# A change to a kernel

A Trainium2 kernel in Tile. Each change is traced through the code before it is run; then its result is given, and at the end why.

## The inputs

From the reference program:

~~~python
D_MODEL = 1024
BATCH = 1
SEQ = 256
DEPTH = 1
N_HEADS = 8
HEAD_DIM = 128
ATTN_WIDTH = N_HEADS * HEAD_DIM
CONV_WIDTH = 1024
CONV_K = 3
MOBA_BLOCK = 256
MOBA_TOPK = 3
Q_CHUNK = 8
N_BUCKETS = 32
MAX_DISTANCE = 128
EPS = 1e-6
IN_WIDTHS = (ATTN_WIDTH, ATTN_WIDTH, ATTN_WIDTH, ATTN_WIDTH,
             CONV_WIDTH, CONV_WIDTH, CONV_WIDTH, CONV_WIDTH,
             D_MODEL, D_MODEL)
IN_COLS = sum(IN_WIDTHS)
IN_OFFSETS = tuple(int(o) for o in np.cumsum(IN_WIDTHS)[:-1])
kernel_name = "moba_shortconv_gated_hybrid_layer"
_drawn_inputs = setup_inputs
def setup_inputs(seed: int = 0) -> dict:
    key = jax.random.key(seed)
    ks = jax.random.split(key, 13)
    nrm = jax.random.normal
    f32 = jnp.float32
    return {
        "x": nrm(ks[0], (BATCH, SEQ, D_MODEL), f32),
        "c": nrm(ks[1], (BATCH, D_MODEL), f32),
        "norm_g": 1.0 + 0.05 * nrm(ks[2], (DEPTH, D_MODEL), f32),
        "w_ada": 0.5 * D_MODEL ** -0.5 * nrm(ks[3], (DEPTH, D_MODEL, 3 * D_MODEL), f32),
        "b_ada": 0.1 * nrm(ks[4], (DEPTH, 3 * D_MODEL), f32),
        "w_in": D_MODEL ** -0.5 * nrm(ks[5], (DEPTH, D_MODEL, IN_COLS), f32),
        "conv_w": CONV_K ** -0.5 * nrm(ks[6], (DEPTH, CONV_K, CONV_WIDTH), f32),
        "w_o_attn": ATTN_WIDTH ** -0.5 * nrm(ks[7], (DEPTH, ATTN_WIDTH, D_MODEL), f32),
        "w_o_conv": CONV_WIDTH ** -0.5 * nrm(ks[8], (DEPTH, CONV_WIDTH, D_MODEL), f32),
        "w_out": D_MODEL ** -0.5 * nrm(ks[9], (DEPTH, D_MODEL, D_MODEL), f32),
        "rel_bias": 0.5 * nrm(ks[10], (N_BUCKETS, N_HEADS), f32),
        "final_g": 1.0 + 0.05 * nrm(ks[11], (D_MODEL,), f32),
    }
def setup_inputs(seed=0):
    import zlib
    import numpy as np
    out = dict(_drawn_inputs(seed))
    spreads = {}
    factors = {'norm_g': 3.329, 'rel_bias': 4.818}
    for name, (base, spread) in spreads.items():
        noise = np.random.default_rng([zlib.crc32(name.encode()), seed]).standard_normal(out[name].shape)
        drawn = base * np.exp(spread * noise) if base else spread * noise
        out[name] = __import__('jax').numpy.asarray(drawn.astype(out[name].dtype))
    for name, factor in factors.items():
        out[name] = (out[name] * factor).astype(out[name].dtype)
    return out
~~~

## The kernel

This version passes the check below. Parts that the changes do not touch are left out, as marked.

~~~python
import math
from contextlib import ExitStack
import numpy as np
import concourse.bass as bass
import concourse.tile as tile
from concourse import mybir
from concourse.masks import make_identity
from concourse._compat import with_exitstack
F32 = mybir.dt.float32
F32R = mybir.dt.float32r
AF = mybir.ActivationFunctionType
ALU = mybir.AluOpType
PSUM = bass.MemoryType.PSUM
P = 128
D = 1024
S = 256
NH = 8
KT = D // P
NT = 16
EPS = 1e-6
NEG = -1.0e30
BLK = {n: i * D for i, n in enumerate(("q", "k", "v", "ga", "cb", "cc", "cx", "gc", "ma", "mc"))}
WARM = 6
WARM2 = 3
HALF = 8
AHEAD = 3
EARLY = 2
CUTS = (384, 704, D)
UNITS = ([("ada", i) for i in range(KT)] + [("gate", i) for i in range(4)]
         + [("v", n, kh) for n in range(2) for kh in range(2)]
         + [(b, j) for b in ("cc", "cx", "cb", "ga", "gc") for j in range(4)]
         + [(b, n, kh) for b in ("ma", "mc", "oa", "oc", "wo") for n in range(2) for kh in range(2)])
UNIT = {key: i for i, key in enumerate(UNITS)}
@with_exitstack
def layer_kernel(ctx: ExitStack, tc, x, c, vec, wp_all, slab_all, onehot, final_g, out):
    nc = tc.nc
    x, out = x[0], out[0]
    const = ctx.enter_context(tc.tile_pool(name="const", bufs=1))
    big = ctx.enter_context(tc.tile_pool(name="big", bufs=1))
    wp = ctx.enter_context(tc.tile_pool(name="wp", bufs=3))
    tp = ctx.enter_context(tc.tile_pool(name="tp", bufs=2))
    ps = ctx.enter_context(tc.tile_pool(name="ps", bufs=1, space=PSUM))
    RAW_BUFS = 5
    ring, turn = list(range(8)), [0]
    def bank(name, at=None):
        if at is None:
            at = ring[turn[0] % len(ring)]
            turn[0] += 1
        return ps.tile([P, 512], F32, tag=f"b{at}", name=name)
    def raw_tile(shape, name):
        return wp.tile(shape, F32, tag="raw", name=name, bufs=RAW_BUFS)
    def load(key, name):
        t = raw_tile([P, 2048], name)
        nc.sync.dma_start(t, wp_all[UNIT[key]])
        return t
    def split(raw, shape, name, n=1, pin=lambda i: i):
        hi = wp.tile(shape, F32R, tag="hi", name=name + "h")
        lo = wp.tile(shape, F32R, tag="lo", name=name + "l")
        w = shape[1] // n
        for i in range(n):
            s = slice(i * w, (i + 1) * w)
            pin(nc.scalar.activation(hi[:, s], raw[:, s], AF.Copy))
            pin(nc.vector.tensor_sub(lo[:, s], raw[:, s], hi[:, s].bitcast(F32)))
        return hi, lo
    pin = tc.keep_in_program_order
    H = big.tile([P, KT, 512], F32R, tag="H", name="H")
    QK = big.tile([P, 2 * NH, S], F32, tag="QK", name="QK")
    V = big.tile([P, 2, D], F32, tag="V", name="V")
    xx = big.tile([P, 4, D], F32, tag="GA", name="xx")
    xnT = big.tile([P, KT, S], F32, tag="BI", name="xnT")
    wide = big.tile([P, 2 * D], F32, tag="W2", name="wide")
    csb, cs = wide[:, 0:D], wide[:, D:D + P]
    oneh, rv = wide[0:32, D + P:D + 4 * P + NH], wide[0:NH, D + 4 * P + NH:D + 7 * P + NH]
    crows = const.tile([KT, P], F32, name="crows")
    vecs = const.tile([56, P], F32, name="vecs")
    ident = const.tile([P, P], F32, name="ident")
    ones = const.tile([P, P], F32, name="ones")
    mhalf = const.tile([P, 1], F32, name="mhalf")
    vT = const.tile([P, 56], F32, name="vT")
    scs = const.tile([P, KT, 2], F32, name="scs")
    half = const.tile([P, 2], F32, name="half")
    msc = const.tile([P, KT], F32, name="msc")
    gcol = const.tile([P, KT], F32, name="gcol")
    adas, slabs, hfs, his, los = {}, {}, {}, {}, {}
    def load_ada(i, parts=range(2)):
        if i not in adas:
            adas[i] = big.tile([P, 2048], F32, tag=("AT", "YB", "V")[i % 3], name=f"ada{i}")
        unit = wp_all[UNIT["ada", i]]
        for s in parts:
            src = bass.AP(tensor=unit.tensor, offset=unit.offset + s * P * D, ap=[[D, P], [1, D]])
            pin(nc.sync.dma_start(adas[i][:, s * D:(s + 1) * D], src))
    def load_slab(i, h):
        if h == 0:
            slabs[i] = raw_tile([P, NT * P], f"slab{i}")
        cols = slice(HALF * P, NT * P) if h else slice(0, HALF * P)
        pin(nc.sync.dma_start(slabs[i][:, cols], slab_all[(2 * i + h) * P:(2 * i + h + 1) * P, :]))
    def load_ktile(i):
        load_slab(i, 0)
        if i + 1 < KT:
            load_ada(i + 1, range(1 if i == EARLY else 2))
        load_slab(i, 1)
        if i == EARLY:
            load_ada(i + 1, [1])
# ... lines 104 to 121 left out
    warmup = const.tile([P, 1], F32, name="warmup")
    pin(nc.scalar.activation(warmup, mhalf, AF.Sigmoid))
    wt = bank("wt")
    def warm(n):
        for _ in range(n):
            pin(nc.tensor.matmul(wt[:, 0:P], ones, ones, start=True, stop=True))
    def inv_rms(ms, name):
        r = tp.tile([P, 1], F32, tag="rs", name=name)
        pin(nc.gpsimd.tensor_tensor(r, ms, mhalf, op=ALU.pow))
        return r
    def bias(i, s):
        return msc[:, i:i + 1] if s else vT[:, 8 + 2 * i:9 + 2 * i]
    def first_dots(a):
        for s in range(2):
            src = adas[0][:, a * D + s * 512:a * D + (s + 1) * 512]
            pin(nc.vector.tensor_tensor_reduce(src, src, pc[a], vT[:, 0:1] if s else 1.0,
                                               half[:, s:s + 1] if a else bias(0, s), ALU.mult, ALU.add,
                                               scs[:, 0, s:s + 1] if a else half[:, s:s + 1]))
    def wide_dot(i, parts=range(2)):
        for s in parts:
            src = adas[i][:, s * D:(s + 1) * D]
            pin(nc.vector.tensor_tensor_reduce(src, src, csb, vT[:, i:i + 1] if s else 1.0, bias(i, s),
                                               ALU.mult, ALU.add, scs[:, i, s:s + 1]))
    def modulated(i, dst):
        pin(nc.scalar.activation(dst, xnT[:, i, :], AF.Identity, scale=scs[:, i, 1:2], bias=scs[:, i, 0:1]))
    def full_h(i):
        hfs[i] = tp.tile([P, S], F32, tag="low", name=f"hf{i}", bufs=4)
        modulated(i, hfs[i])
    def high_h(i):
        modulated(i, H[:, i, 0:S])
    def low_h(i):
        pin(nc.vector.tensor_sub(H[:, i, S:2 * S], hfs[i], H[:, i, 0:S].bitcast(F32)))
    def span(h):
        return range(h * HALF, (h + 1) * HALF)
    def split_slab(i, h):
        if i not in his:
            his[i] = wp.tile([P, NT * P], F32R, tag="hi", name=f"slab{i}h")
            los[i] = wp.tile([P, NT * P], F32R, tag="lo", name=f"slab{i}l")
        js = span(h)
        cols = slice(js[0] * P, (js[-1] + 1) * P)
        pin(nc.scalar.activation(his[i][:, cols], slabs[i][:, cols], AF.Copy))
    def low_slab(i, h, n=1):
        js = span(h)
        w = len(js) * P // n
        for c0 in range(js[0] * P, (js[-1] + 1) * P, w):
            cols = slice(c0, c0 + w)
            pin(nc.vector.tensor_sub(los[i][:, cols], slabs[i][:, cols], his[i][:, cols].bitcast(F32)))
    def passes(i, acc, order):
        for w, x, js, last in order:
            for j in js:
                pin(nc.tensor.matmul(acc[j // 2][:, (j % 2) * S:(j % 2 + 1) * S], w[i][:, j * P:(j + 1) * P], x,
                                     start=(i == 0 and j // 2 not in opened), stop=(i == KT - 1 and last == 1),
                                     skip_group_check=True))
                opened.add(j // 2)
    def xn_trans(t, k):
        c0 = (k % 2) * S + t * P
        pin(nc.tensor.transpose(px[k // 2][:, c0:c0 + P], xx[:, t, k * P:(k + 1) * P], ident))
    ss = tp.tile([P, 2], F32, name="ss")
# ... lines 180 to 183 left out
    def broadcast(n):
        for k in range(4 * n, 4 * n + 4):
            col = ident[:, k:k + 1]
            row = bass.AP(tensor=col.tensor, offset=col.offset, ap=[col.ap[0], [0, P]])
            pin(nc.tensor.matmul(pc[n][:, (k % 4) * P:(k % 4 + 1) * P], row, cs, start=True, stop=True))
    def csb_part(n):
        pin(nc.vector.tensor_copy(csb[:, n * 512:(n + 1) * 512], pc[n]))
    def xn_pair(g):
        return xnT[:, 2 * g:2 * g + 2, :].rearrange("p a b -> p (a b)")
# ... lines 193 to 205 left out
    r0 = inv_rms(ss[:, 0:1], "r0")
    pin(nc.scalar.activation(flat[:, 2 * D + 1:3 * D + 2], flat[:, D:2 * D + 1], AF.Square, scale=D ** -0.5,
                             accum_out=ss[:, 1:2]))
    r1 = inv_rms(ss[:, 1:2], "r1")
    quarters = [slice(q * S, (q + 1) * S) for q in range(4)]
    for cols in quarters[0:2]:
        pin(nc.scalar.activation(xx[:, 1, cols], xx[:, 1, cols], AF.Copy, scale=r1))
    pin(nc.gpsimd.tensor_scalar_mul(xx[:, 1, quarters[2]], xx[:, 1, quarters[2]], r1))
    first_dots(0)
    pin(nc.vector.tensor_scalar_mul(xx[:, 0, :], xx[:, 0, :], r0))
# ... lines 216 to 219 left out
    def xn_group(g, t):
        for k in range(2 * g, 2 * g + 2):
            xn_trans(t, k)
    for g in range(4):
        xn_group(g, 0)
    warm(WARM2)
    for g in range(4):
        xn_group(g, 1)
    hfs[0] = tp.tile([P, S], F32, tag="low", name="hf0", bufs=4)
    pin(nc.scalar.activation(hfs[0], px[0][:, 0:S], AF.Identity, scale=scs[:, 0, 1:2], bias=scs[:, 0, 0:1]))
    pin(nc.scalar.activation(H[:, 0, 0:S], hfs[0], AF.Copy))
    pin(nc.scalar.activation(xnT[:, 1, :], px[0][:, S:], AF.Copy))
    pin(nc.scalar.activation(rv[:, 127:], pb[:, 127:], AF.Copy))
    low_h(0)
    split_slab(0, 1)
    acc = [bank(f"acc{j}") for j in range(4)]
    opened = set()
    pin(nc.vector.tensor_copy(xn_pair(1), px[1]))
    for g in (2, 3):
        pin(nc.scalar.activation(xn_pair(g), px[g], AF.Copy))
    acc += [bank(f"acc{j}") for j in range(4, 8)]
    rvd = tc.dram_tile([NH, 3 * P], F32, name="rvd")
    pin(nc.gpsimd.dma_start(rvd, rv))
    for i in range(KT):
        if i + AHEAD < KT:
            load_ktile(i + AHEAD)
        if i:
            split_slab(i, 1)
        if i == EARLY:
            wide_dot(i + 1, [0])
            low_slab(i, 1)
            wide_dot(i + 1, [1])
        else:
            if i + 1 < KT:
                wide_dot(i + 1)
            low_slab(i, 1)
        a, b = span(0), span(1)
        hh, hl = H[:, i, 0:S], H[:, i, S:2 * S]
        order = ((his, hh, a, 0), (los, hh, a, 0), (his, hl, a, 1)) if i else ((slabs, hfs[0], a, 0),)
        passes(i, acc, order + ((his, hh, b, 0), (his, hl, b, 0), (los, hh, b, 1)))
        if i + 2 < KT:
# ... lines 261 to 265 left out
        elif i + 1 < KT:
# ... lines 267 to 270 left out
            low_h(i + 1)
    def evac(j, on_vector):
        h = 2 * j % NH
        dst = QK.rearrange("p (h w) s -> p h w s", w=2)[:, h:h + 2, 2 * j // NH, :]
        src = acc[j].rearrange("p (a b) -> p a b", a=2)
        scale = float(P) ** -0.5 if 2 * j < NH else 1.0
        if not on_vector:
            pin(nc.scalar.activation(dst, src, AF.Copy, scale=scale))
        elif 2 * j < NH:
            pin(nc.vector.tensor_scalar_mul(dst, src, scale))
        else:
            pin(nc.vector.tensor_copy(dst, src))
    def vsplit(kh):
        raw = load(("v", 0, kh), f"wv0{kh}").rearrange("p (k n) -> p k n", k=4)
        return split(raw, [P, 4, 512], f"v0{kh}", 2, pin)
    v0 = []
    for j in range(NT // 2):
        if j < 2:
            evac(j, j == 0)
            v0.append(vsplit(j))
        else:
            evac(j, j % 2 == 1)
    BI = big.tile([P, NH, 256], F32, tag="BI", name="BI")
    nc.scalar.dma_start(BI, bass.AP(tensor=rvd.tensor, offset=rvd.offset, ap=[[1, P], [3 * P, NH], [1, 256]]))
    def fold(a, dst, name):
        low = tp.tile([P, S], F32, tag="low", name="low" + name, bufs=4)
        nc.scalar.activation(low, a[:, S:], AF.Copy)
        nc.vector.tensor_add(dst, a[:, 0:S], low)
    def tmp(tag, name, bufs=2):
        return tp.tile([P, 2, S], F32, tag=tag, name=name, bufs=bufs)
    def unit(key, rhs, dst):
        name = f"{key[0]}{key[1]}"
        raw = load(key, "w" + name).rearrange("p (k n) -> p k n", k=KT)
        hi, lo = split(raw, [P, KT, 256], name)
        for t in range(2):
            a = bank(f"a{name}{t}")
            cols = slice(t * P, (t + 1) * P)
            for k in range(KT):
                nc.tensor.matmul(a, hi[:, k, cols], rhs[:, k, :], start=(k == 0), stop=False)
            for k in range(KT):
                nc.tensor.matmul(a[:, S:], lo[:, k, cols], rhs[:, k, 0:S], start=False, stop=(k == KT - 1))
            fold(a, dst[:, t, :], f"{name}{t}")
        return dst
    def put(src, dst, j, pin=lambda i: i):
        pin(nc.scalar.activation(dst[:, 2 * j:2 * j + 2, 0:S], src, AF.Copy))
        pin(nc.vector.tensor_sub(dst[:, 2 * j:2 * j + 2, S:], src, dst[:, 2 * j:2 * j + 2, 0:S].bitcast(F32)))
    def rows_mm(a, xs, t, hi, lo, k0, cols, first, last):
        for k4 in range(4):
            k = k0 + k4
            xh = xs[:, k, t * P:(t + 1) * P]
            xl = xs[:, k, S + t * P:S + (t + 1) * P]
            nc.tensor.matmul(a, xh, hi[:, k4, cols], start=(first and k4 == 0), stop=False, skip_group_check=True)
            nc.tensor.matmul(a, xh, lo[:, k4, cols], start=False, stop=False, skip_group_check=True)
            nc.tensor.matmul(a, xl, hi[:, k4, cols], start=False, stop=(last and k4 == 3), skip_group_check=True)
    def rows_half(blk, n, xs, ready=None):
        a = [bank(f"a{blk}{n}{t}") for t in range(2)]
        for kh in range(2):
            if ready:
                hi, lo = ready[kh]
            else:
                raw = load((blk, n, kh), f"w{blk}{n}{kh}").rearrange("p (k n) -> p k n", k=4)
                hi, lo = split(raw, [P, 4, 512], f"{blk}{n}{kh}")
            for t in range(2):
                rows_mm(a[t], xs, t, hi, lo, 4 * kh, slice(0, 512), kh == 0, kh == 1)
        return a
    for n in range(2):
        av = rows_half("v", n, H, None if n else v0)
        for t in range(2):
            nc.scalar.activation(V[:, t, 512 * n:512 * (n + 1)], av[t], AF.Copy)
    def gate_part(i):
        t = load(("gate", i), f"gate{i}")
        for b in range(2):
            src = t[:, b * D:(b + 1) * D]
            d = 2 * i + b
            nc.vector.tensor_tensor_reduce(src, src, csb, 1.0, vT[:, 24 + d:25 + d], ALU.mult, ALU.add, gcol[:, d:d + 1])
    AT = big.tile([P, NH, S], F32, tag="AT", name="AT")
    softmax, weights = {}, {}
    AX = big.tile([P, 3, 1536], F32R, tag="GA", name="AX")
    def hi_lo(i, c0, w, a):
        return [AX[:, i, c0 + s * a * w:c0 + (s + 1) * a * w].rearrange("p (a w) -> p a w", a=a) for s in range(2)]
    def put_halves(dst, src):
        hi, lo = dst
        nc.scalar.activation(hi, src, AF.Copy)
        nc.vector.tensor_sub(lo, src, hi.bitcast(F32))
    def heads_of(i):
        return range(2 * i, 2 * i + 2)
    def att_prep(i):
        qk = QK.rearrange("p (h a) b -> p h (a b)", a=2)[:, 2 * i:2 * i + 2, P:]
        put_halves(hi_lo(i % 2, 0, 3 * P, 2), qk)
    def att_scores(i):
        his, los = hi_lo(i % 2, 0, 3 * P, 2)
        pS = [bank(f"pS{h}") for h in heads_of(i)]
        for a, h in zip(pS, heads_of(i)):
            nc.tensor.matmul(a[:, 0:P], QK[:, 2 * h, 0:P], QK[:, 2 * h + 1, 0:P], start=True, stop=True)
        for g in range(2):
            (qh, kh), (ql, kl) = ((t[:, g, 0:P], t[:, g, P:]) for t in (his, los))
            for j, (q, k) in enumerate(((qh, kh), (qh, kl), (ql, kh))):
                nc.tensor.matmul(pS[g][:, P:384], q, k, start=(j == 0), stop=(j == 2))
        E = tp.tile([P, 2, 384], F32, tag="L", name=f"L{i}", bufs=1)
        mx = tp.tile([P, 12], F32, tag="mx", name=f"mx{i}")
        rr = tp.tile([P, 4], F32, tag="rr", name=f"rr{i}")
        blocks = [(g, 2 * g + b, slice(b * P, P + 2 * b * P)) for g in range(2) for b in range(2)]
        for g, j, cols in blocks:
            rows = BI[:, 2 * i + g, 0:cols.stop - cols.start][:, ::-1]
            nc.vector.tensor_tensor_reduce(E[:, g, cols], pS[g][:, cols], rows, 1.0, -3.0e38, ALU.add, ALU.max,
                                           mx[:, j:j + 1])
        nc.vector.tensor_scalar_mul(mx[:, 4:8], mx[:, 0:4], -1.0)
# ... lines 378 to 384 left out
    def att_trans(i):
        put_halves(hi_lo(2, 0, S, 1), V[:, 0:1, 2 * i * P:2 * (i + 1) * P])
        ET = tp.tile([P, 2, P], F32, tag="ET", name=f"ET{i}", bufs=1)
        pT = [bank(f"pT{h}") for h in heads_of(i)]
        for g in range(2):
            for b in range(3):
                cols = slice(b * P, (b + 1) * P)
                nc.tensor.transpose(pT[g][:, cols], softmax[i][:, g, cols], ident)
        his, los = hi_lo(2, 2 * S, S, 2)
        for g in range(2):
            put_halves((his[:, g], los[:, g]), pT[g][:, 0:S])
            nc.scalar.activation(ET[:, g], pT[g][:, S:384], AF.Copy)
        weights[i] = ET
    def att_out(i):
        pO = bank(f"pO{i}")
        (vh, vl), (eh, el) = hi_lo(2, 0, S, 1), hi_lo(2, 2 * S, S, 2)
        for g in range(2):
            cols = slice(g * P, (g + 1) * P)
            for j, (v, e) in enumerate(((vh, eh), (vh, el), (vl, eh))):
                pin(nc.tensor.matmul(pO[:, g * S:(g + 1) * S], v[:, 0, cols], e[:, g], start=(g == j == 0),
                                     stop=False, skip_group_check=True))
        for g, h in enumerate(heads_of(i)):
            pin(nc.tensor.matmul(pO[:, g * S + P:(g + 1) * S], V[:, 1, h * P:(h + 1) * P], weights[i][:, g],
                                 start=False, stop=(g == 1), skip_group_check=True))
        nc.scalar.activation(AT[:, 2 * i:2 * i + 2, :].rearrange("p a b -> p (a b)"), pO, AF.Copy)
    YB = big.tile([P, KT, S], F32, tag="YB", name="YB")
    slots = [[] for _ in range(14)]
    for i in range(NH // 2):
        slots[max(3 * i - 2, 0)].append((att_prep, i))
        slots[3 * i].append((att_scores, i))
        slots[3 * i + 3].append((att_trans, i))
        slots[13 if 2 * i + 2 == NH else 3 * i + 6].append((att_out, i))
    def run_slot(i):
        for f, h in slots[i]:
            f(h)
    n = 0
    for j in range(4):
        cc = unit(("cc", j), H, tmp("cc", f"cc{j}"))
        run_slot(n)
        n += 1
        cx = unit(("cx", j), H, tmp("cx", f"cx{j}"))
        run_slot(n)
        nc.vector.tensor_mul(cc, cc, cx)
        y = tmp("y", f"y{j}")
        for t in range(2):
            i = 2 * j + t
            nc.scalar.activation(y[:, t, :], cc[:, t, :], AF.Copy, scale=vT[:, 48 + i:49 + i])
            nc.vector.scalar_tensor_tensor(y[:, t, 1:], cc[:, t, 0:S - 1], vT[:, 40 + i:41 + i], y[:, t, 1:],
                                           op0=ALU.mult, op1=ALU.add)
            nc.vector.scalar_tensor_tensor(y[:, t, 2:], cc[:, t, 0:S - 2], vT[:, 32 + i:33 + i], y[:, t, 2:],
                                           op0=ALU.mult, op1=ALU.add)
        n += 1
        gate_part(j)
        cb = unit(("cb", j), H, tmp("cx", f"cb{j}"))
        nc.vector.tensor_mul(YB[:, 2 * j:2 * j + 2, :], cb, y)
        run_slot(n)
        n += 1
    GA = big.tile([P, KT, 512], F32R, tag="GA", name="GA")
    GC = big.tile([P, KT, 512], F32R, tag="QK", name="GC")
    def gated(blk, src, dst, j):
        g = unit((blk, j), H, tmp("cc", f"{blk}{j}"))
        sg = tmp("y", f"s{blk}{j}")
        nc.scalar.activation(sg, g, AF.Silu)
        nc.vector.tensor_mul(sg, sg, src[:, 2 * j:2 * j + 2, :])
        put(sg, dst, j)
    def rows_tile(blk, n, kh, xs, a):
        raw = load((blk, n, kh), f"w{blk}{n}{kh}").rearrange("p (k n) -> p k n", k=4)
        hi, lo = split(raw, [P, 4, 512], f"{blk}{n}{kh}")
        for t in range(2):
            rows_mm(a[t], xs, t, hi, lo, 4 * kh, slice(0, 512), kh == 0, kh == 1)
    def pair(blk, n):
        return [bank(f"a{blk}{n}{t}") for t in range(2)]
    def add_on(t, key):
        pin(nc.gpsimd.dma_start(t, wp_all[UNIT[key]], accum_op=ALU.add))
    def combos(x, name, tags):
        f = raw_tile([P, 2048], "f" + name).rearrange("p (k n) -> p k n", k=KT)
        nc.vector.tensor_add(f, x[:, :, 0:S].bitcast(F32), x[:, :, S:].bitcast(F32))
        out = {}
        def quarter(t, kh):
            return f[:, 4 * kh:4 * kh + 4, t * P:(t + 1) * P]
        def combo(i, op, a, b, tag):
            v = tp.tile([P, 4, P], F32, tag=tag, name=f"v{name}{i}", bufs=2)
            op(v, a, b)
            dst = homes[i // 3][:, i % 2]
            nc.scalar.activation(dst[:, :, 0:P], v, AF.Copy)
            nc.vector.tensor_sub(dst[:, :, P:], v, dst[:, :, 0:P].bitcast(F32))
            out[i] = dst
            return v
        homes = [big.tile([P, 2, 4, S], F32R, tag=tag, name=f"sx{name}{tag}") for tag in tags]
        v1 = combo(1, nc.vector.tensor_sub, quarter(1, 0), quarter(1, 1), "cx")
        combo(0, nc.vector.tensor_sub, quarter(0, 0), quarter(1, 0), "cc")
        v2 = combo(3, nc.vector.tensor_sub, v1, quarter(0, 0), "y")
        combo(4, nc.vector.tensor_add, v2, quarter(0, 1), "cx")
        return {3: out[0], 1: out[1], 2: out[3], 4: out[4]}
    class Seven:
        def __init__(self, blk, x, sink, home):
            self.blk, self.x, self.sink, self.home = blk, x, sink, home
        def key(self, r, c):
            return (self.blk, c - 1, r - 1)
        def begin(self):
            self.sum = big.tile([P, 2048], F32, tag=self.home, name=self.blk + "sum")
            pin(nc.gpsimd.dma_start(self.sum, wp_all[UNIT[self.key(1, 2)]]))
            add_on(self.sum, self.key(2, 2))
        def begin_first(self):
            self.first = load(self.key(1, 2), self.blk + "t1")
            add_on(self.first, self.key(1, 1))
        def product(self, a, raw, name, start, s=0, t=0, kh=0):
            hi, lo = split(raw.rearrange("p (k n) -> p k n", k=4), [P, 4, 512], self.blk + name)
            for k in range(4):
                if s:
                    xh, xl = self.sx[s][:, k, 0:P], self.sx[s][:, k, P:]
                else:
                    xh = self.x[:, 4 * kh + k, t * P:(t + 1) * P]
                    xl = self.x[:, 4 * kh + k, S + t * P:S + (t + 1) * P]
                for i, (w, xp) in enumerate(((hi, xh), (lo, xh), (hi, xl))):
                    nc.tensor.matmul(a, xp, w[:, k], start=(start and k == i == 0), stop=(k == 3 and i == 2),
                                     skip_group_check=True)
        def quad(self, name):
            return tp.tile([P, 512], F32, tag="q", name=self.blk + name, bufs=3)
        def kept(self, a, name):
            t = self.quad(name)
            nc.scalar.activation(t, a, AF.Copy)
            return t
        def load(self, r, c):
            return load(self.key(r, c), f"w{self.blk}{r}{c}")
        def p7(self):
            self.b = bank(self.blk + "B", 1)
            self.product(self.b, self.sum, "p7", True, s=3)
            self.q7 = self.kept(self.b, "q7")
            add_on(self.sum, self.key(1, 1))
        def p5(self):
            self.c = bank(self.blk + "C", 2)
            self.product(self.c, self.first, "p5", True, s=1)
        def p1(self):
            self.a = bank(self.blk + "A", 0)
            self.product(self.a, self.load(1, 1), "p1", True, t=0, kh=0)
            self.q1 = self.kept(self.a, "q1")
        def p6(self):
            self.product(self.b, self.sum, "p6", False, s=2)
            u3 = self.quad("u3")
            nc.vector.tensor_add(u3, self.b, self.q1)
            nc.vector.tensor_sub(self.q7, u3, self.q7)
            nc.vector.tensor_sub(u3, self.c, u3)
            self.sink(1, 1, u3)
        def p2(self):
            self.w21 = self.load(2, 1)
            self.product(self.a, self.w21, "p2", False, t=0, kh=1)
            self.sink(0, 0, self.a)
        def p4(self):
            nc.vector.tensor_add(self.sum, self.sum, self.w21)
            self.product(self.b, self.sum, "p4", False, t=1, kh=1)
            nc.vector.tensor_add(self.q1, self.b, self.q1)
            self.sink(1, 0, self.q1)
        def p3(self):
            self.product(self.c, self.load(2, 2), "p3", False, s=4)
            nc.vector.tensor_sub(self.q7, self.c, self.q7)
            self.sink(0, 1, self.q7)
    def part(x, t, n):
        return x[:, t, 512 * n:512 * (n + 1)]
    def to_gate(t, n, v):
        nc.scalar.activation(part(SC, t, n), v, AF.Sigmoid)
    def to_merge(t, n, v):
        nc.vector.tensor_mul(part(SC, t, n), part(SC, t, n), v)
    banks = {}
    def tile(blk, n, kh):
        if kh == 0:
            banks[blk] = pair(blk, n)
        a = banks[blk]
        rows_tile(blk, n, kh, GA if blk == "oa" else H, a)
        if kh and blk == "ma":
            for t in range(2):
                nc.scalar.activation(part(SA, t, n), a[t], AF.Sigmoid)
        elif kh:
            for t in range(2):
                pin(nc.vector.tensor_mul(part(SA, t, n), part(SA, t, n), a[t]))
    mc, oc = Seven("mc", H, to_gate, "W2"), Seven("oc", GC, to_merge, "V")
    mc.begin()
    ring[:] = range(3, 8)
    turn[0] = 4
    for j in range(4):
        gated("gc", YB, GC, j)
        if j < 2:
            run_slot(n + j)
        if j == 1:
            pgt = bank("pgt")
            nc.tensor.transpose(pgt[0:KT, 0:P], gcol, ident)
            grow = tp.tile([KT, P], F32, tag="mx", name="grow")
            nc.scalar.activation(grow, pgt[0:KT, 0:P], AF.Copy)
            gd = tc.dram_tile([KT, P], F32, name="gd")
            nc.scalar.dma_start(gd, grow)
            mc.begin_first()
            mc.sx = combos(H, "h", ("V", "BI"))
    SC = big.tile([P, 2, D], F32, tag="YB", name="SC")
    gated("ga", AT, GA, 0)
    mc.p7()
    gated("ga", AT, GA, 1)
    mc.p5()
    oc.begin()
    gated("ga", AT, GA, 2)
    mc.p1()
    mc.p6()
    gated("ga", AT, GA, 3)
    SA = big.tile([P, 2, D], F32, tag="AT", name="SA")
    mc.p2()
    tile("ma", 0, 0)
    mc.p4()
    oc.begin_first()
    tile("ma", 0, 1)
    mc.p3()
    oc.sx = combos(GC, "c", ("W2", "BI"))
    tile("ma", 1, 0)
    oc.p7()
    tile("ma", 1, 1)
    oc.p5()
    tile("oa", 0, 0)
    oc.p1()
    oc.p6()
    tile("oa", 0, 1)
    oc.p2()
    oc.p4()
    gf = big.tile([P, 2 * D], F32, tag="V", name="gf")
    gb, fg = gf[:, 0:D], gf[:, D:]
    pin(nc.gpsimd.dma_start(gb, bass.AP(tensor=gd.tensor, offset=gd.offset, ap=[[0, P], [1, D]])))
    def joined(n, ts=range(2)):
        for t in ts:
            pin(nc.vector.tensor_add(part(SA, t, n), part(SA, t, n), part(SC, t, n)))
    joined(0)
    oc.p3()
    M = big.tile([P, KT, 512], F32R, tag="H", name="M")
    wo = {}
    def wo_raw(n, kh):
        return load(("wo", n, kh), f"wo{n}{kh}").rearrange("p (k n) -> p k n", k=4)
    def gated_rows(raw):
        g = gb[:, 512:]
        g = bass.AP(tensor=g.tensor, offset=g.offset, ap=[g.ap[0], [0, 4], g.ap[1]])
        pin(nc.vector.tensor_mul(raw, raw, g))
    def wo_split(n, kh, raw, pin=lambda i: i):
        wo[n, kh] = split(raw, [P, 4, 512], f"o{n}{kh}", 1, pin)
    MR = SA
    def turned(n):
        for j in range(2 * n, 2 * n + 2):
            pm = bank(f"pm{j}")
            for k in range(2 * j, 2 * j + 2):
                for t in range(2):
                    c0 = (k % 2) * S + t * P
                    nc.tensor.transpose(pm[:, c0:c0 + P], MR[:, t, k * P:(k + 1) * P], ident)
            put(pm.rearrange("p (a b) -> p a b", a=2), M, j, pin)
# ... lines 632 to 636 left out
    turn[0] = 2
    raws = [wo_raw(i // 2, i % 2) for i in range(3)]
    gated_rows(raws[2])
    for kh in range(2):
        wo_split(0, kh, raws[kh])
    XR = big.tile([P, 2, D], F32, tag="W2", name="XR")
    for t in range(2):
        for c0 in (0, 512):
            nc.sync.dma_start(XR[:, t, c0:c0 + 512], x[t * P:(t + 1) * P, c0:c0 + 512])
    TT = big.tile([P, 2, D], F32, tag="BI", name="TT")
    SQ = big.tile([P, 2, 512], F32, tag="YB", name="SQ")
    nc.sync.dma_start(fg, bass.AP(tensor=final_g.tensor, offset=final_g.offset, ap=[[0, P], [1, D]]))
    s8 = const.tile([P, 8], F32, name="s8")
    def preset(name, at, t, cols):
        a = bank(name, at)[:, 0:cols.stop - cols.start]
        pin(nc.scalar.activation(a, XR[:, t, cols], AF.Copy))
        return a
    def square(src, t, slot):
        w = src.shape[-1]
        pin(nc.scalar.activation(SQ[:, t, 0:w], src, AF.Square, scale=D ** -0.5, accum_out=s8[:, slot:slot + 1]))
    def gain(src, t, cols):
        pin(nc.vector.tensor_mul(TT[:, t, cols], src, fg[:, cols]))
    def summed(name, slot, base):
        ms = tp.tile([P, 1], F32, tag="ms", name=name)
        pin(nc.vector.scalar_tensor_tensor(ms, s8[:, slot:slot + 1], EPS, s8[:, base:base + 1], op0=ALU.add,
                                           op1=ALU.add))
        return ms
    def root(ms, t, power=None):
        r = tp.tile([P, 1], F32, tag="rs", name=f"rf{t}")
        nc.gpsimd.tensor_tensor(r, ms, mhalf if power is None else power, op=ALU.pow)
        return r
    def store(q, t, c0, c1):
        q.dma_start(out[t * P:(t + 1) * P, c0:c1], TT[:, t, c0:c1])
    half = const.tile([P, 1], F32, name="half")
# ... lines 671 to 673 left out
    held = [preset("ao2", 0, 0, upper[0]), preset("ao3", 1, 1, upper[1]), last[:, 0:S]]
# ... lines 675 to 677 left out
    for kh in range(2):
# ... lines 679 to 693 left out
    def output(i, kh):
        cols = slice(upper[i].start - 512, upper[i].stop - 512)
        rows_mm(held[i], M, int(i > 0), *wo[1, kh], 4 * kh, cols, False, kh == 1)
# ... lines 697 to 711 left out
    ms = tp.tile([P, 1], F32, tag="ms", name="ms2")
# ... lines 713 to 715 left out
    for c0, c1 in zip(CUTS, CUTS[1:]):
# ... lines 717 to 720 left out
_BUCKET_START = list(range(17)) + [19, 21, 24, 27, 31, 35, 40, 46, 52, 59, 67, 77, 87, 99, 113]
def _onehot():
    e = np.zeros((32, 384), np.float32)
    for dist in range(256):
        b = max(i for i in range(32) if _BUCKET_START[i] <= dist)
        e[b, 127 + dist] = 1.0
    return e
def _cols(w, c0):
    return w[:, c0:c0 + 256].reshape(KT, P, 256).transpose(1, 0, 2).reshape(P, 2048)
def _rows(w, c0, kh):
    return w[kh * 512:(kh + 1) * 512, c0:c0 + 512].reshape(4, P, 512).transpose(1, 0, 2).reshape(P, 2048)
def _halves(w):
    return w.reshape(P, 2, D).transpose(1, 0, 2).reshape(P, 2048)
def _ada(w, cols, cuts):
    t = [w[:, c0:c0 + P].T for c0 in cols]
    return np.concatenate([h[:, a * 512:b * 512] for a, b in zip(cuts, cuts[1:]) for h in t], axis=1)
# ... lines 737 to 740 left out
    for key in UNITS:
        blk = key[0]
# ... lines 743 to 746 left out
        elif blk in ("v", "ma", "mc"):
            units.append(_rows(w_in, BLK[blk] + 512 * key[1], key[2]))
        elif blk in w_o:
# ... lines 750 to 758 left out
def kernel(**inputs):
# ... lines 760 to 763 left out
    for name, a in _layout({n: np.asarray(a) for n, a in inputs.items()}).items():
        a = np.ascontiguousarray(a)
        arrays[f"in_{name}_dram"] = a
        args.append(nc.dram_tensor(f"in_{name}_dram", a.shape, mybir.dt.from_np(a.dtype), kind="ExternalInput").ap())
    args.append(nc.dram_tensor("out_0_dram", (1, S, D), F32, kind="ExternalOutput").ap())
# ... lines 769 to 773 left out
~~~

## The check

Each version is built for the chip and then run in the instruction-level simulator with its race detector on. The run must end, and the outputs must be finite and agree with the reference within bounds. A version can fail by a data race, a semaphore race, a deadlock, NaN or inf, wrong values, a read of memory that it has not written, or a refusal by the build. The simulator fills memory that was never written with NaN and refuses most reads of bytes that still belong to an earlier tile. Tile gives a tile its slot at its first write; tiles of one tag take their slots in the order in which the code first writes them, while other ready work may be reordered; a deadlock over slots is found when the kernel is built.

## Change 1, to the kernel above

~~~diff
--- before.py
+++ after.py
@@ -40,15 +40,18 @@
     wp = ctx.enter_context(tc.tile_pool(name="wp", bufs=3))
     tp = ctx.enter_context(tc.tile_pool(name="tp", bufs=2))
     ps = ctx.enter_context(tc.tile_pool(name="ps", bufs=1, space=PSUM))
-    RAW_BUFS = 5
+    raw_ring = list(range(5))
     ring, turn = list(range(8)), [0]
     def bank(name, at=None):
         if at is None:
             at = ring[turn[0] % len(ring)]
             turn[0] += 1
         return ps.tile([P, 512], F32, tag=f"b{at}", name=name)
-    def raw_tile(shape, name):
-        return wp.tile(shape, F32, tag="raw", name=name, bufs=RAW_BUFS)
+    def raw_tile(shape, name, at=None, dtype=F32):
+        if at is None:
+            at = raw_ring.pop(0)
+            raw_ring.append(at)
+        return wp.tile(shape, dtype, tag=f"r{at}", name=name, bufs=1)
     def load(key, name):
         t = raw_tile([P, 2048], name)
         nc.sync.dma_start(t, wp_all[UNIT[key]])
@@ -69,7 +72,8 @@
     xx = big.tile([P, 4, D], F32, tag="GA", name="xx")
     xnT = big.tile([P, KT, S], F32, tag="BI", name="xnT")
     wide = big.tile([P, 2 * D], F32, tag="W2", name="wide")
-    csb, cs = wide[:, 0:D], wide[:, D:D + P]
+    quads = big.tile([P, 3 * 512], F32, tag="Q6", name="quads")
+    csb, cs = quads[:, 0:D], wide[:, D:D + P]
     oneh, rv = wide[0:32, D + P:D + 4 * P + NH], wide[0:NH, D + 4 * P + NH:D + 7 * P + NH]
     crows = const.tile([KT, P], F32, name="crows")
     vecs = const.tile([56, P], F32, name="vecs")
@@ -145,7 +149,7 @@
     def modulated(i, dst):
         pin(nc.scalar.activation(dst, xnT[:, i, :], AF.Identity, scale=scs[:, i, 1:2], bias=scs[:, i, 0:1]))
     def full_h(i):
-        hfs[i] = tp.tile([P, S], F32, tag="low", name=f"hf{i}", bufs=4)
+        hfs[i] = xnT[:, i, :]
         modulated(i, hfs[i])
     def high_h(i):
         modulated(i, H[:, i, 0:S])
@@ -225,7 +229,7 @@
     warm(WARM2)
     for g in range(4):
         xn_group(g, 1)
-    hfs[0] = tp.tile([P, S], F32, tag="low", name="hf0", bufs=4)
+    hfs[0] = xnT[:, 0, :]
     pin(nc.scalar.activation(hfs[0], px[0][:, 0:S], AF.Identity, scale=scs[:, 0, 1:2], bias=scs[:, 0, 0:1]))
     pin(nc.scalar.activation(H[:, 0, 0:S], hfs[0], AF.Copy))
     pin(nc.scalar.activation(xnT[:, 1, :], px[0][:, S:], AF.Copy))
@@ -240,9 +244,15 @@
     acc += [bank(f"acc{j}") for j in range(4, 8)]
     rvd = tc.dram_tile([NH, 3 * P], F32, name="rvd")
     pin(nc.gpsimd.dma_start(rvd, rv))
+    def add_on(t, key):
+        pin(nc.gpsimd.dma_start(t, wp_all[UNIT[key]], accum_op=ALU.add))
     for i in range(KT):
         if i + AHEAD < KT:
             load_ktile(i + AHEAD)
+        if i + AHEAD == KT:
+            vsum = big.tile([P, 2048], F32, tag="W2", name="vsum")
+            pin(nc.sync.dma_start(vsum, wp_all[UNIT["v", 1, 0]]))
+            add_on(vsum, ("v", 0, 0))
         if i:
             split_slab(i, 1)
         if i == EARLY:
@@ -280,17 +290,37 @@
             pin(nc.vector.tensor_scalar_mul(dst, src, scale))
         else:
             pin(nc.vector.tensor_copy(dst, src))
-    def vsplit(kh):
-        raw = load(("v", 0, kh), f"wv0{kh}").rearrange("p (k n) -> p k n", k=4)
-        return split(raw, [P, 4, 512], f"v0{kh}", 2, pin)
-    v0 = []
     for j in range(NT // 2):
-        if j < 2:
-            evac(j, j == 0)
-            v0.append(vsplit(j))
+        if j == 0:
+            evac(j, True)
+            raw = load(("v", 0, 0), "wv11").rearrange("p (k n) -> p k n", k=4)
+            v11 = split(raw, [P, 4, 512], "vp1", 2, pin)
         else:
             evac(j, j % 2 == 1)
-    BI = big.tile([P, NH, 256], F32, tag="BI", name="BI")
+    def quarter(f, t, kh):
+        return f[:, 4 * kh:4 * kh + 4, t * P:(t + 1) * P]
+    def combine(f):
+        f00, f01, f10, f11 = (quarter(f, t, kh) for t in range(2) for kh in range(2))
+        nc.vector.tensor_sub(f11, f10, f11)
+        nc.vector.tensor_sub(f10, f00, f10)
+        nc.vector.tensor_sub(f00, f11, f00)
+        nc.vector.tensor_add(f01, f00, f01)
+    def put_halves(dst, src):
+        hi, lo = dst
+        nc.scalar.activation(hi, src, AF.Copy)
+        nc.vector.tensor_sub(lo, src, hi.bitcast(F32))
+    COMBO = {1: (1, 1), 2: (0, 0), 3: (1, 0), 4: (0, 1)}
+    def combo_halves(f, homes):
+        out = {}
+        for s, dst in homes:
+            out[s] = dst[:, :, 0:P], dst[:, :, P:]
+            put_halves(out[s], quarter(f, *COMBO[s]))
+        return out
+    combine(xnT)
+    VX = big.tile([P, 4, 4, S], F32R, tag="GA", name="VX")
+    vsx = combo_halves(xnT, [(s, VX[:, i]) for i, s in enumerate((1, 4, 2, 3))])
+    raw_ring.remove(4)
+    BI = raw_tile([P, NH, 256], "BI", 4)
     nc.scalar.dma_start(BI, bass.AP(tensor=rvd.tensor, offset=rvd.offset, ap=[[1, P], [3 * P, NH], [1, 256]]))
     def fold(a, dst, name):
         low = tp.tile([P, S], F32, tag="low", name="low" + name, bufs=4)
@@ -322,36 +352,58 @@
             nc.tensor.matmul(a, xh, hi[:, k4, cols], start=(first and k4 == 0), stop=False, skip_group_check=True)
             nc.tensor.matmul(a, xh, lo[:, k4, cols], start=False, stop=False, skip_group_check=True)
             nc.tensor.matmul(a, xl, hi[:, k4, cols], start=False, stop=(last and k4 == 3), skip_group_check=True)
-    def rows_half(blk, n, xs, ready=None):
-        a = [bank(f"a{blk}{n}{t}") for t in range(2)]
-        for kh in range(2):
-            if ready:
-                hi, lo = ready[kh]
-            else:
-                raw = load((blk, n, kh), f"w{blk}{n}{kh}").rearrange("p (k n) -> p k n", k=4)
-                hi, lo = split(raw, [P, 4, 512], f"{blk}{n}{kh}")
-            for t in range(2):
-                rows_mm(a[t], xs, t, hi, lo, 4 * kh, slice(0, 512), kh == 0, kh == 1)
-        return a
-    for n in range(2):
-        av = rows_half("v", n, H, None if n else v0)
-        for t in range(2):
-            nc.scalar.activation(V[:, t, 512 * n:512 * (n + 1)], av[t], AF.Copy)
+    def product(a, raw, name, xs, start, ready=None):
+        hi, lo = ready or split(raw.rearrange("p (k n) -> p k n", k=4), [P, 4, 512], name)
+        for k in range(4):
+            xh, xl = (v[:, k, :] for v in xs)
+            for i, (w, xp) in enumerate(((hi, xh), (lo, xh), (hi, xl))):
+                nc.tensor.matmul(a, xp, w[:, k], start=(start and k == i == 0), stop=(k == 3 and i == 2),
+                                 skip_group_check=True)
+    def own(x, t, kh):
+        return tuple(x[:, 4 * kh:4 * kh + 4, c0 + t * P:c0 + (t + 1) * P] for c0 in (0, S))
+    VQ = big.tile([P, 3, 512], F32, tag="AT", name="VQ")
+    vb = [ps.tile([P, 512], F32, tag=f"b{i}", name=f"v{c}") for i, c in enumerate("ABC")]
+    def v_at(t, n):
+        return V[:, t, 512 * n:512 * (n + 1)]
+    def v1():
+        product(vb[0], None, "vp1", own(H, 0, 0), True, v11)
+        nc.scalar.activation(VQ[:, 1], vb[0], AF.Copy)
+    def v5():
+        product(vb[2], vsum, "vp5", vsx[1], True)
+        nc.scalar.activation(VQ[:, 0], vb[2], AF.Copy)
+        add_on(vsum, ("v", 1, 1))
+    held = {}
+    def v3():
+        held["raw"] = load(("v", 1, 1), "wv22")
+        held["at"] = raw_ring.pop()
+        product(vb[2], held["raw"], "vp3", vsx[4], False)
+        add_on(held["raw"], ("v", 1, 0))
+    def v6():
+        product(vb[1], vsum, "vp6", vsx[2], True)
+        nc.vector.tensor_add(VQ[:, 2], vb[1], VQ[:, 1])
+        nc.vector.tensor_sub(VQ[:, 0], VQ[:, 0], VQ[:, 1])
+        nc.vector.tensor_sub(v_at(0, 1), vb[2], VQ[:, 2])
+    def v7():
+        product(vb[1], held["raw"], "vp7", vsx[3], False)
+        raw_ring.append(held["at"])
+        nc.vector.tensor_sub(v_at(1, 1), VQ[:, 0], vb[1])
+    def v2():
+        raw = load(("v", 0, 1), "wv21")
+        product(vb[0], raw, "vp2", own(H, 0, 1), False)
+        nc.scalar.activation(v_at(0, 0), vb[0], AF.Copy)
+        nc.vector.tensor_add(vsum, vsum, raw)
+    def v4():
+        product(vb[1], vsum, "vp4", own(H, 1, 1), False)
+        nc.vector.tensor_add(v_at(1, 0), vb[1], VQ[:, 1])
     def gate_part(i):
         t = load(("gate", i), f"gate{i}")
         for b in range(2):
             src = t[:, b * D:(b + 1) * D]
             d = 2 * i + b
             nc.vector.tensor_tensor_reduce(src, src, csb, 1.0, vT[:, 24 + d:25 + d], ALU.mult, ALU.add, gcol[:, d:d + 1])
-    AT = big.tile([P, NH, S], F32, tag="AT", name="AT")
     softmax, weights = {}, {}
-    AX = big.tile([P, 3, 1536], F32R, tag="GA", name="AX")
     def hi_lo(i, c0, w, a):
         return [AX[:, i, c0 + s * a * w:c0 + (s + 1) * a * w].rearrange("p (a w) -> p a w", a=a) for s in range(2)]
-    def put_halves(dst, src):
-        hi, lo = dst
-        nc.scalar.activation(hi, src, AF.Copy)
-        nc.vector.tensor_sub(lo, src, hi.bitcast(F32))
     def heads_of(i):
         return range(2 * i, 2 * i + 2)
     def att_prep(i):
@@ -410,19 +462,35 @@
     YB = big.tile([P, KT, S], F32, tag="YB", name="YB")
     slots = [[] for _ in range(14)]
     for i in range(NH // 2):
-        slots[max(3 * i - 2, 0)].append((att_prep, i))
-        slots[3 * i].append((att_scores, i))
-        slots[3 * i + 3].append((att_trans, i))
-        slots[13 if 2 * i + 2 == NH else 3 * i + 6].append((att_out, i))
+        slots[2 * i + 3].append((att_prep, i))
+        slots[2 * i + 4].append((att_scores, i))
+        slots[2 * i + 6].append((att_trans, i))
+        slots[13 if 2 * i + 2 == NH else 2 * i + 8].append((att_out, i))
+    early = {-1: [v1], 0: [v5], 1: [v3], 2: [v6], 3: [v7, v2], 4: [v4]}
     def run_slot(i):
         for f, h in slots[i]:
             f(h)
+    def run_early(i):
+        for f in early.get(i, ()):
+            f()
     n = 0
+    run_early(-1)
+    ring[:] = range(3, 8)
+    turn[0] = 0
     for j in range(4):
+        if j == 2:
+            ring[:] = [*range(3, 8), *range(3)]
+            turn[0] = 0
         cc = unit(("cc", j), H, tmp("cc", f"cc{j}"))
+        run_early(n)
+        if n == 3:
+            AX = big.tile([P, 3, 1536], F32R, tag="GA", name="AX")
         run_slot(n)
         n += 1
         cx = unit(("cx", j), H, tmp("cx", f"cx{j}"))
+        run_early(n)
+        if n == 4:
+            AT = big.tile([P, NH, S], F32, tag="AT", name="AT")
         run_slot(n)
         nc.vector.tensor_mul(cc, cc, cx)
         y = tmp("y", f"y{j}")
@@ -434,9 +502,11 @@
             nc.vector.scalar_tensor_tensor(y[:, t, 2:], cc[:, t, 0:S - 2], vT[:, 32 + i:33 + i], y[:, t, 2:],
                                            op0=ALU.mult, op1=ALU.add)
         n += 1
-        gate_part(j)
+        if j > 1:
+            gate_part(j - 2)
         cb = unit(("cb", j), H, tmp("cx", f"cb{j}"))
         nc.vector.tensor_mul(YB[:, 2 * j:2 * j + 2, :], cb, y)
+        run_early(n)
         run_slot(n)
         n += 1
     GA = big.tile([P, KT, 512], F32R, tag="GA", name="GA")
@@ -454,8 +524,6 @@
             rows_mm(a[t], xs, t, hi, lo, 4 * kh, slice(0, 512), kh == 0, kh == 1)
     def pair(blk, n):
         return [bank(f"a{blk}{n}{t}") for t in range(2)]
-    def add_on(t, key):
-        pin(nc.gpsimd.dma_start(t, wp_all[UNIT[key]], accum_op=ALU.add))
     def combos(x, name, tags):
         f = raw_tile([P, 2048], "f" + name).rearrange("p (k n) -> p k n", k=KT)
         nc.vector.tensor_add(f, x[:, :, 0:S].bitcast(F32), x[:, :, S:].bitcast(F32))
@@ -475,7 +543,8 @@
         combo(0, nc.vector.tensor_sub, quarter(0, 0), quarter(1, 0), "cc")
         v2 = combo(3, nc.vector.tensor_sub, v1, quarter(0, 0), "y")
         combo(4, nc.vector.tensor_add, v2, quarter(0, 1), "cx")
-        return {3: out[0], 1: out[1], 2: out[3], 4: out[4]}
+        return {s: (out[i][:, :, 0:P], out[i][:, :, P:]) for s, i in ((3, 0), (1, 1), (2, 3), (4, 4))}
+    turn3 = [0]
     class Seven:
         def __init__(self, blk, x, sink, home):
             self.blk, self.x, self.sink, self.home = blk, x, sink, home
@@ -485,22 +554,16 @@
             self.sum = big.tile([P, 2048], F32, tag=self.home, name=self.blk + "sum")
             pin(nc.gpsimd.dma_start(self.sum, wp_all[UNIT[self.key(1, 2)]]))
             add_on(self.sum, self.key(2, 2))
-        def begin_first(self):
-            self.first = load(self.key(1, 2), self.blk + "t1")
+        def begin_first(self, t):
+            self.first = t
+            pin(nc.gpsimd.dma_start(t, wp_all[UNIT[self.key(1, 2)]]))
             add_on(self.first, self.key(1, 1))
         def product(self, a, raw, name, start, s=0, t=0, kh=0):
-            hi, lo = split(raw.rearrange("p (k n) -> p k n", k=4), [P, 4, 512], self.blk + name)
-            for k in range(4):
-                if s:
-                    xh, xl = self.sx[s][:, k, 0:P], self.sx[s][:, k, P:]
-                else:
-                    xh = self.x[:, 4 * kh + k, t * P:(t + 1) * P]
-                    xl = self.x[:, 4 * kh + k, S + t * P:S + (t + 1) * P]
-                for i, (w, xp) in enumerate(((hi, xh), (lo, xh), (hi, xl))):
-                    nc.tensor.matmul(a, xp, w[:, k], start=(start and k == i == 0), stop=(k == 3 and i == 2),
-                                     skip_group_check=True)
+            product(a, raw, self.blk + name, self.sx[s] if s else own(self.x, t, kh), start)
         def quad(self, name):
-            return tp.tile([P, 512], F32, tag="q", name=self.blk + name, bufs=3)
+            turn3[0] += 1
+            c0 = turn3[0] % 3 * 512
+            return quads[:, c0:c0 + 512]
         def kept(self, a, name):
             t = self.quad(name)
             nc.scalar.activation(t, a, AF.Copy)
@@ -566,14 +629,18 @@
         if j < 2:
             run_slot(n + j)
         if j == 1:
-            pgt = bank("pgt")
-            nc.tensor.transpose(pgt[0:KT, 0:P], gcol, ident)
-            grow = tp.tile([KT, P], F32, tag="mx", name="grow")
-            nc.scalar.activation(grow, pgt[0:KT, 0:P], AF.Copy)
-            gd = tc.dram_tile([KT, P], F32, name="gd")
-            nc.scalar.dma_start(gd, grow)
-            mc.begin_first()
-            mc.sx = combos(H, "h", ("V", "BI"))
+            homes = (big.tile([P, 2, 4, S], F32R, tag="V", name="sxV"),
+                     raw_tile([P, 2, 4, S], "sxR", 4, F32R))
+            mc.sx = combo_halves(xnT, [(s, homes[i // 2][:, i % 2]) for i, s in enumerate((3, 1, 2, 4))])
+            mc.begin_first(big.tile([P, 2 * D], F32, tag="BI", name="mcfirst"))
+        if j < 2:
+            gate_part(2 + j)
+    pgt = bank("pgt")
+    nc.tensor.transpose(pgt[0:KT, 0:P], gcol, ident)
+    grow = tp.tile([KT, P], F32, tag="mx", name="grow")
+    nc.scalar.activation(grow, pgt[0:KT, 0:P], AF.Copy)
+    gd = tc.dram_tile([KT, P], F32, name="gd")
+    nc.scalar.dma_start(gd, grow)
     SC = big.tile([P, 2, D], F32, tag="YB", name="SC")
     gated("ga", AT, GA, 0)
     mc.p7()
@@ -585,12 +652,12 @@
     mc.p6()
     gated("ga", AT, GA, 3)
     SA = big.tile([P, 2, D], F32, tag="AT", name="SA")
+    mc.p3()
+    oc.begin_first(raw_tile([P, 2 * D], "ocfirst", 4))
     mc.p2()
     tile("ma", 0, 0)
     mc.p4()
-    oc.begin_first()
     tile("ma", 0, 1)
-    mc.p3()
     oc.sx = combos(GC, "c", ("W2", "BI"))
     tile("ma", 1, 0)
     oc.p7()
~~~

### Trace

1. Hunks in order.
- `raw` tag (5 bufs) becomes tags `r0`..`r4` of one buf each, taken from `raw_ring`.
- New `quads` [P,1536] F32, tag Q6; `csb` moves into `quads[:, 0:D]`.
- `hfs[i]` and `hfs[0]` become views of `xnT`.
- `add_on` moves up; `vsum` (tag W2) is loaded at i = 5.
- `vsplit` is replaced by `v11`; `combine(xnT)` works in place; `VX` takes tag GA; `BI` goes to r4.
- V is computed by seven products `v1`..`v7` in banks b0..b2; `VQ` takes tag AT.
- `AT` and `AX` are allocated later; attention slots shift; the bank ring changes; `gate_part` comes later.
- `Seven`: `begin_first(t)`, `quad` as slices of `quads`; `mc.p3` moves before `mc.p2` and `mc.p4`.

2. Does writing `hfs[i]` in place modulate twice? `modulated(i, hfs[i])` reads `xnT[:, i, :]` and now writes the same bytes. `high_h(i)` is unchanged: `modulated(i, H[:, i, 0:S])`, which also reads `xnT[:, i, :]`.
- If `high_h` runs first, then hi = round(m), xnT = m, lo = m − hi, and all is right.
- If `full_h` runs first, then hi = m·s + b and lo = m − hi. The sum hi + lo still equals m up to the rounding of lo. The products compute hi·wh + hi·wl + lo·wh and drop lo·wl. With lo of the size of m, that term is about m times the F32R rounding of w, a small precision loss.
- The calls are in lines 261 to 270, which are left out. Neither order gives a gross error.
- `xnT[:, 0, :]` is written by the activation from `px[0][:, 0:S]` before `low_h(0)` and `passes` read it.

3. V algebra. Let a11, a12 be token tile 0 with k-halves 0 and 1, and a21, a22 tile 1. W11 = (v,0,0), W21 = (v,0,1), W12 = (v,1,0), W22 = (v,1,1).
- `combine`: f11 = S1 = a21−a22; f10 = S3 = a11−a21; f00 = S2 = a21−a22−a11; f01 = S4 = S2+a12. `COMBO` maps 1→f11, 2→f00, 3→f10, 4→f01, which matches.
- P1 = a11W11; P5 = S1(W11+W12); P3 = S4·W22; P6 = S2(W11+W12+W22); P7 = S3(W22+W12); P2 = a12W21; P4 = a22(W11+W12+W22+W21).
- `v_at(0,1)` = P5+P3−P6−P1. W11: S1−S2−a11 = 0. W12: S1−S2 = a11. W22: S4−S2 = a12. Correct.
- `v_at(1,1)` = P5−P1−P6−P7. W11: 0. W12: a11−S3 = a21. W22: −S2−S3 = a22. Correct.
- `v_at(1,0)` = P6+P7+P4+P1. W11: S2+a22+a11 = a21. W12 and W22: S2+S3+a22 = 0. W21: a22. Correct.
- `v_at(0,0)` = P1+P2.

4. Written-bits for `vb`. `v1` (b0), `v5` (b2) and `v6` (b1) open with start=True over the whole bank. From `v1` on the ring is 3..7, so no other start lands on b0..b2 until j = 2 (n = 6), after `v4` at n = 4. No vector instruction here has two PSUM inputs.

5. Raw ring. After `remove(4)` four entries remain.
- In `v3`, `load` pops the front and appends it, and `raw_ring.pop()` removes that same entry; `v7` appends it back. `add_on(held["raw"])` follows the split's reads as a tracked write.
- Could an early slab block a tag? The old single tag had five slots as well. Slabs i..i+3 are live at once, fewer than five.
- r4: `BI` is last read by `att_scores(3)` in slot 10. `sxR` is written at gc j = 1 and holds s = 2 and 4, read by `mc.p6` and `mc.p3`. `mc.p3` now precedes `ocfirst` on r4, which explains the move.

6. Tag lifetimes in `big`.
- W2: `wide` still holds `cs`, `oneh` and `rv`, all last read before the k loop. Then `vsum` (last read in `v4`), `mc.sum` (`mc.p4`), then the oc home. `csb` has left W2, so `wide_dot` does not block `vsum`.
- GA: `VX` is last read in `v7` at n = 3; `AX` is first written by `att_prep(0)` in slot 3, after `run_early(3)`. Slot 13 runs at gc j = 1, before `gated("ga", ...)` writes GA.
- AT: `ada6` → `VQ` (last read in `v4`) → `AT` (first written in slot 8).
- V: first written in `v6`, complete at n = 4; `att_trans(0)` is slot 6. `sxV` follows `run_slot(13)`.
- BI: `xnT` is last read by `combo_halves` at j = 1, then `mcfirst` is written.
No cycle appears.

7. AX reuse with the new slots. Prep 3, 5, 7, 9; scores 4, 6, 8, 10; trans 6, 8, 10, 12; out 8, 10, 12, 13.
- `AX[:, 2]` is written by trans(i+1) in the same slot as out(i). The list is filled in order of i, so slot 8 is [out0, trans1, scores2]: out0 reads before trans1 overwrites. Slots 10 and 12 follow the same pattern.
- `E` has bufs=1. Slot 6 is [trans0, scores1], so the old contents are read first. The softmax tail is left out.
- prep(2) in slot 7 overwrites `AX[:, 0]` after scores(0) in slot 4.

8. `quads` against `csb`. The last `gate_part(3)` runs at gc j = 1; the first `quad` write is in `mc.p7`, later, on the same tile, so the dependency is tracked.
- Rotation: q7 → slice 1, q1 → slice 2, u3 → slice 0, the same again for oc.
- `oc.p7` writes slice 1 after `mc.p3` has sunk it. `oc.p1` writes slice 2 after `mc.p4`.

9. `mc.sx` is built from the combined `xnT`. The old meanings were s3 = q00−q10, s1 = q10−q11, s2 = s1−q00, s4 = s2+q01, equal to step 3. `mc.p3` needs `self.c` (p5) and `q7` (p6), both earlier. `gcol` entries 0..7 are written by gate parts 0, 1 (j = 2, 3) and 2, 3 before the transpose. `held` is rebound to a list only after `v7`.

10. Legality. The accumulating DMAs are on gpsimd with F32 on both sides. r4 holds F32 and F32R tiles of 8192 B under one tag, as the `big` tags already mix dtypes. Banks at j = 2: ring [3..7, 0..2]; the later `ring[:] = range(3, 8)` is unchanged.

11. Space. Q6 adds 6144 B; tag `q` (3 × 2048 = 6144 B) disappears. `sxV` = 2·4·256·4 = 8192 B, `VX` = 16384 B (below tag GA's 18432 B, set by `AX`), `VQ` = 6144 B < 8192 B. The raw tags are 5 × 8192 B as before. Net growth is zero.

12. Weighing. No printed line yields a certain fault. The riskiest new access is the in-place write of `xnT` in `full_h`, whose order against `high_h` is left out. It is closed by `low_h`: `tensor_sub(H[:, i, S:2 * S], hfs[i], H[:, i, 0:S]...)`, which keeps hi + lo near m in either order, at some cost in precision. A deviation beyond the bounds is the main remaining risk, a slot deadlock the second. The version is expected to pass.

Verdict before the run: it passes the check (chance of passing: 62 in 100).

### Result

The version passed the check.

## Why change 1 passed

A near version deadlocked:

~~~text
DeadlockException: Deadlock detected!
Tile wga0_1925 (needed by I-1926, InstDMACopy from kernel.py::57) is waiting for a slot of tag 'r0' of pool 'wp' (bufs=1); all of that tag's slots are held by mct1_1796.
Tile woc11_2490 (needed by I-2491, InstDMACopy from kernel.py::57) is waiting for a slot of tag 'r4' of pool 'wp' (bufs=1); all of that tag's slots are held by sxR_1800.
Tile wmc21_2212 (needed by I-2213, InstDMACopy from kernel.py::57) is waiting for a slot of tag 'r2' of pool 'wp' (bufs=1); all of that tag's slots are held by wga1_1996.
[cut]
~~~

From that version to this one:

~~~diff
--- before.py
+++ after.py
@@ -555,6 +555,7 @@
             pin(nc.gpsimd.dma_start(self.sum, wp_all[UNIT[self.key(1, 2)]]))
             add_on(self.sum, self.key(2, 2))
-        def begin_first(self):
-            self.first = load(self.key(1, 2), self.blk + "t1")
+        def begin_first(self, t):
+            self.first = t
+            pin(nc.gpsimd.dma_start(t, wp_all[UNIT[self.key(1, 2)]]))
             add_on(self.first, self.key(1, 1))
         def product(self, a, raw, name, start, s=0, t=0, kh=0):
@@ -629,8 +630,8 @@
             run_slot(n + j)
         if j == 1:
-            mc.begin_first()
             homes = (big.tile([P, 2, 4, S], F32R, tag="V", name="sxV"),
                      raw_tile([P, 2, 4, S], "sxR", 4, F32R))
             mc.sx = combo_halves(xnT, [(s, homes[i // 2][:, i % 2]) for i, s in enumerate((3, 1, 2, 4))])
+            mc.begin_first(big.tile([P, 2 * D], F32, tag="BI", name="mcfirst"))
         if j < 2:
             gate_part(2 + j)
@@ -652,11 +653,10 @@
     gated("ga", AT, GA, 3)
     SA = big.tile([P, 2, D], F32, tag="AT", name="SA")
+    mc.p3()
+    oc.begin_first(raw_tile([P, 2 * D], "ocfirst", 4))
     mc.p2()
     tile("ma", 0, 0)
     mc.p4()
-    oc.begin_first()
     tile("ma", 0, 1)
-    mc.p3()
-    raw_ring.append(4)
     oc.sx = combos(GC, "c", ("W2", "BI"))
     tile("ma", 1, 0)
~~~

The weakest place is the weight ring. Every `r{at}` tag has `bufs=1`, and after `raw_ring.remove(4)` only four tags rotate, so a tile kept across several loads is met again by its own tag. The rule comes from the code and the builder's slot allocation: the next tile of a tag with `bufs=1` cannot be written until the last reader of the previous one is done.

In the near version `self.first = load(self.key(1, 2), self.blk + "t1")` put `mct1` on r0. Its reader is the split in `mc.p5`, written after `gated("ga", AT, GA, 0)` and `mc.p7()`. The message shows `wga0_1925` waiting for r0, held by `mct1_1796`. The message is cut, so the closing edge is inferred: likely the shared `hi`/`lo` tags, first written in code order, put the ga0 split before the p5 split.

Here `mc.begin_first(big.tile(..., tag="BI", name="mcfirst"))` takes that tile off the ring. It follows `combo_halves(xnT, ...)`, the last read of `xnT` on BI. The oc counterpart is `raw_tile([P, 2 * D], "ocfirst", 4)`, on a tag outside the ring, and `mc.p3()`, the last reader of `sxR`, now precedes it. The message's `woc11_2490` waiting on `sxR_1800` is likely a consequence of the first block. A chip run: not run.

The trace in hindsight. The forecast was right. Steps 5 and 6 closed the slot risk in part: `mc.p3` before `ocfirst` on r4, and `xnT` read out before `mcfirst` on BI. The trace never said that `mcfirst` and `ocfirst` must stay off the four-tag ring, which the near version's message shows for the mc tile alone, and step 12 ranked precision above deadlock. Step 2 rested on the left-out calls of `full_h` and `high_h`; steps 5 and 6 rested partly on left-out early loads and reads of `wide`; step 7 on the left-out softmax tail. The pass settles, for the simulator, that the in-place `xnT` write stays within bounds and that no slot cycle exists; it does not show the call order.

To carry over. When a multi-buffer tag becomes a hand-rotated ring of `bufs=1` tags, follow each long-lived tile: count the loads until its tag comes round, and check that its last reader is written in the code before that next load.
